# Conditioned layer with stick-breaking attention, window pooling and sixteen routed experts

A Trainium2 kernel in Tile, and a series of changes to it. Each change is traced through the code, then its result is given.

The kernel normalises and modulates 1024 tokens, then runs 32 attention units (`NPAIR` head pairs times `NT` query blocks) interleaved with projection and pooling work. In a unit, TensorE forms scores in `zz` PSUM tiles, ScalarE writes sigmoids into `E` and `N`, VectorE scans `N` into running products, and transposes feed the product with `V`. After the output projection and routing, sixteen experts run in turn: `load_group` streams weight groups through eleven `RAW` buffers, and `split_group` feeds the three `HR`/`LR` slots that `mm_split` reads by index. Blocks of up to 128 tokens take the main path and further tokens take the `tc.If` path; results are added into `ybuf` by indirect DMA until the last expert finishes the rows. Tile derives the semaphores from the recorded reads and writes, and `after` adds ordering edges.

## The inputs

The reference program's inputs, by name, type and shape:

~~~text
x: float32 [1, 1024, 1024]
c: float32 [1, 1024]
w_ada: float32 [1, 1024, 6144]
b_ada: float32 [1, 6144]
w_in: float32 [1, 1024, 2048]
w_pool: float32 [1, 4, 128, 128]
pool_scale: float32 [1, 512]
w_out: float32 [1, 1024, 1024]
ln1_g: float32 [1, 1024]
ln1_b: float32 [1, 1024]
w_router_group: float32 [1, 1024, 4]
b_router_group: float32 [1, 4]
w_router_expert: float32 [1, 1024, 16]
b_router_expert: float32 [1, 16]
w_gate: float32 [1, 16, 1024, 512]
w_up: float32 [1, 16, 1024, 512]
w_down: float32 [1, 16, 512, 1024]
ln2_g: float32 [1, 1024]
ln2_b: float32 [1, 1024]
~~~

## The kernel

This version passes the check below. Parts that the changes do not touch are left out, as marked.

~~~python
from contextlib import ExitStack
import numpy as np
import concourse.bass as bass
import concourse.tile as tile
from concourse import mybir
from concourse._compat import with_exitstack
F32 = mybir.dt.float32
F32R = mybir.dt.float32r
BF16 = mybir.dt.bfloat16
I32 = mybir.dt.int32
AF = mybir.ActivationFunctionType
OP = mybir.AluOpType
PSUM = bass.MemoryType.PSUM
DRAM = bass.MemoryType.DRAM
P = 128
S = 1024
D = 1024
NT = S // P
KC = D // P
HD = 64
HB = 64
PICK = (mybir.EngineType.Pool, lambda nc: nc.gpsimd)
HALF = (slice(0, HD), slice(HD, P))
TG = 2
NPAIR = 4
ALPHA = 2.0 ** 0.25
EPS = 1e-5
NE = 16
NCH = 24
GRP = 4
NG = NCH // GRP
NOTOK = 4096
NS = 2
ND = NE - NS
L2 = 1
L4 = 2
NB = 2
PY = 1
PT = 0.0
NFILL = 47
NSB = NFILL - 2
XN = "dppdpapp"
ADS = 1
XD = ()
SGD = 0
SGA = 1
WS = "vvvv"
PRE = 0
SPLIT = 800
NSP = 5
RB = 0
TB = 1
MT = 2
MP_ = 6
TURNS = (0, 13, 1, 12, 2, 11, 3, 10, 4, 9, 5, 8, 6, 7)
LS = 800
# ... lines 57 to 60 left out
BATCH = ((1, 0), (3, 2), (5, 4), (6, 6), (7, 7))
ADA = (0, 2, 4, 6, 8, 11, 14, 17, 20)
AB = 6
WB = 3
XA0 = 4
WO = (4, 8)
WOP = (1, 3, 5, 7)
WL = (0, 0)
ULV = ()
XL = ((), (), (4,), (5,), (6,), (), (7,), ())
ADA2 = 2
FILL = (3, "q1", "k1", 2, "q2", "k2", 1, "q3", 0, "k3")
FS = 720
FACT = (1, 3, 4, 5, 6, 7)
FL = 2
UP = tuple(range(8))
DN = tuple(range(7, -1, -1))
ORDERS = (UP, UP, DN, DN)
WINDOWS = (2, 4, 8, 16)
def row_bcast(ap, n, off=0):
    return bass.AP(tensor=ap.tensor, offset=ap.offset + off, ap=[[0, P], [1, n]])
@with_exitstack
def hybrid_layer(ctx: ExitStack, tc: tile.TileContext, x, c, w_ada, b_ada, w_qk, w_v, w_p, w_pool,
                 pool_scale, w_out, ln1_g, ln1_b, w_r, b_r, w_moe, ln2_g, ln2_b, eye, out):
    nc = tc.nc
    consts = ctx.enter_context(tc.tile_pool(name="consts", bufs=1))
    dram = ctx.enter_context(tc.tile_pool(name="dram", bufs=1, space=DRAM))
    pss = ExitStack()
    ps = pss.enter_context(tc.tile_pool(name="ps", bufs=2, space=PSUM))
    ybuf = dram.tile([S, D], F32, name="ybuf")
    u2d = dram.tile([S, D], F32, name="u2d")
    table = dram.tile([P * P, 2], F32, name="table")
    modrow = dram.tile([32, P], F32, name="modrow")
    nc.scalar.preload_act_table_set("sigmoid_and_others")
    diff = consts.tile([P, P], I32, name="diff")
    nc.gpsimd.iota(diff, pattern=[[1, P]], base=0, channel_multiplier=-1)
    ident = consts.tile([P, P], F32, name="ident")
    nc.sync.dma_start(ident, eye)
    tri = consts.tile([P, P], BF16, name="tri")
    nc.vector.tensor_scalar(tri, diff, 0.0, None, op0=OP.is_gt)
    maskb = consts.tile([P, P], F32, name="maskb")
    nc.vector.tensor_scalar(maskb, tri, 2.0e30, -1.0e30, op0=OP.mult, op1=OP.add)
    zcol = consts.tile([P, 1], F32, name="zcol")
    nc.gpsimd.memset(zcol, 0.0)
    cnt_i = consts.tile([P, 16], I32, name="cnt_i")
    nc.gpsimd.iota(cnt_i, pattern=[[-1, 16]], base=16, channel_multiplier=0)
    rcnt = consts.tile([P, 16], F32, name="rcnt")
    nc.vector.tensor_copy(rcnt, cnt_i)
    nc.vector.reciprocal(rcnt, rcnt)
    sg = consts.tile([P, D], F32, name="sg")
    nhalf = consts.tile([P, 1], F32, name="nhalf")
    nc.gpsimd.memset(nhalf, -0.5)
    mod = consts.tile([P, 48], F32, name="mod")
    bada = consts.tile([P, 48], F32, name="bada")
    nc.sync.dma_start(bada, b_ada)
    pscale = consts.tile([P, 4], F32, name="pscale")
    nc.sync.dma_start(pscale, pool_scale)
    def after(a, b, c=mybir.DependencyClass.NoSync):
        tc.add_manual_dep(b.ins, a.ins.name, mybir.DependencyInfo(c, mybir.DependencyReason.DATA), reason="order")
    def layer_norm_stats(src, st):
        bn = st.tile([P, 2, 6], F32, name="bn")
        for h in range(2):
            nc.vector.bn_stats(bn[:, h], src[:, h * 512:(h + 1) * 512])
        mv = st.tile([P, 2], F32, name="mv")
        nc.vector.bn_aggr(mv, bn.rearrange("p a b -> p (a b)"))
        rs = st.tile([P, 1], F32, name="rs")
# ... lines 127 to 130 left out
    hold = ctx.enter_context(tc.tile_pool(name="hold", bufs=1))
    arena = hold.tile([P, 4, D], F32, name="arena")
    mixT = hold.tile([P, KC, S], F32, name="mixT")
    if True:
        up = ph.enter_context(tc.tile_pool(name="up", side="right", bufs=1))
        uh = up.tile([P, KC, S], F32R, name="uh")
        ul = up.tile([P, KC, S], F32R, name="ul")
        wi = ph.enter_context(tc.tile_pool(name="wi", side="right", bufs=2))
        sgl = [None]
        def load_w(src, raw=None, m="av"):
            raw_first = raw is not None
            if raw is None:
                raw = wi.tile([P, KC, P], F32, name="wraw", bufs=1)
            nc.sync.dma_start(raw, src)
            h = wi.tile([P, KC, P], F32R, name="wh")
            if m[0] == "a":
                ih = nc.scalar.activation(h, raw, AF.Copy)
                if raw_first and SGA:
                    after(sgl[0], ih)
            elif m[0] == "v":
                nc.vector.tensor_copy(h, raw)
            else:
                nc.gpsimd.tensor_copy(h, raw)
            l = wi.tile([P, KC, P], F32R, name="wl")
            (nc.vector if m[1] == "v" else nc.gpsimd).tensor_sub(l, raw, h)
            return h, l
        def evac_q(q):
            return lambda p, cs: nc.scalar.activation(q[:, cs], p, AF.Copy, scale=HD ** -0.5)
        def evac_k(k):
            return lambda p, cs: nc.scalar.activation(k[:, cs], p, AF.Copy)
        Q, K = {}, {}
        def new_q(cpair):
            qk = qk1 if cpair % 2 else qk0
            Q[cpair] = qk.tile([P, S], F32, name="q")
            return evac_q(Q[cpair])
        def new_k(cpair):
            qk = qk1 if cpair % 2 else qk0
            K[cpair] = qk.tile([P, S], F32, name="k")
            return evac_k(K[cpair])
        def ada(d, wt):
            nc.sync.dma_start(wt, w_ada[d])
            nc.vector.tensor_tensor_reduce(wt, wt, sg, 1.0, bada[:, d:d + 1], op0=OP.mult, op1=OP.add,
                                           accum_out=mod[:, d:d + 1])
        with ExitStack() as p1:
            wvp = p1.enter_context(tc.tile_pool(name="wvp", side="right", bufs=1))
            wvl = wvp.tile([P, KC, 512], F32R, name="wvl")
            wvh = wvp.tile([P, KC, 512], F32R, name="wvh")
            def v_mm(pv, i, k):
                ts = slice(i * P, (i + 1) * P)
                nc.tensor.matmul(pv, uh[:, k, ts], wvh[:, k], start=k == 0, stop=False)
                nc.tensor.matmul(pv, uh[:, k, ts], wvl[:, k], start=False, stop=False)
                nc.tensor.matmul(pv, ul[:, k, ts], wvh[:, k], start=False, stop=k == KC - 1)
            def half_mm(k, n, zqk, pv):
                cs = slice(n * 512, (n + 1) * 512)
                for (h, l), o in ((wq, zqk[:, :512]), (wk, zqk[:, 512:])):
                    nc.tensor.matmul(o, h[:, k], uh[:, k, cs], start=k == 0, stop=False)
                    nc.tensor.matmul(o, h[:, k], ul[:, k, cs], start=False, stop=False)
                    nc.tensor.matmul(o, l[:, k], uh[:, k, cs], start=False, stop=k == KC - 1)
                for i in range(4):
                    v_mm(pv[i], 4 * n + i, k)
            def modulate(k, n):
                cs = slice(n * 512, (n + 1) * 512)
                s1, h1 = mod[:, 8 + k:9 + k], mod[:, k:k + 1]
                nc.scalar.activation(uh[:, k, cs], xT[:, k, cs], AF.Identity, bias=h1, scale=s1)
                nc.vector.tensor_scalar(xT[:, k, cs], xT[:, k, cs], s1, h1, op0=OP.mult, op1=OP.add)
                (nc.vector if (k, n) in ULV else nc.gpsimd).tensor_sub(ul[:, k, cs], xT[:, k, cs], uh[:, k, cs])
            def accumulators():
                zqk, zv = ps.tile([P, 1024], F32, name="zz"), ps.tile([P, 1024], F32, name="zz")
                return zqk, [ps.tile([P, 512], F32, name="mm") for _ in range(2)] + [zv[:, :512], zv[:, 512:]]
            xT = mixT
            with ExitStack() as p0:
                adap = p0.enter_context(tc.tile_pool(name="adap", bufs=AB))
                st = p0.enter_context(tc.tile_pool(name="st", bufs=3))
                cc = st.tile([P, KC], F32, name="cc", bufs=1)
                nc.sync.dma_start(cc, c)
                sc = st.tile([P, KC], F32, name="sc", bufs=1)
                nc.scalar.activation(sc, cc, AF.Sigmoid)
                nc.vector.tensor_mul(sc, sc, cc)
                cb = adap.tile([P, KC, P], F32, name="wada")
                nc.vector.tensor_copy(cb, sc[:, :, None].to_broadcast([P, KC, P]))
                pz = ps.tile([P, 1024], F32, name="zz")
# ... lines 212 to 217 left out
                def x_tile(i):
                    xt = arena[:, i] if i < 4 else adap.tile([P, D], F32, name="wada")
                    nc.sync.dma_start(xt, x[i * P:(i + 1) * P])
                    mean, rs = layer_norm_stats(xt, st)
                    nb = st.tile([P, 1], F32, name="nb")
# ... lines 223 to 229 left out
                    for g in range(2):
                        pt = ps.tile([P, 4, P], F32, name="tr")
# ... lines 232 to 243 left out
                def load_qk(r):
                    ww[r] = load_w(w_qk[r], adap.tile([P, KC, P], F32, name="wada"), WS[2 * r:2 * r + 2])
# ... lines 246 to 251 left out
                for k in range(KC):
                    wvr = adap.tile([P, 512], F32, name="wvr", bufs=WB)
                    nc.sync.dma_start(wvr, w_v[:, k])
                    if k == 0 and WL[0] == 1:
                        load_qk(0)
                    ada(8 + k, arena[:, k % 4] if k >= 4 else adap.tile([P, D], F32, name="wada"))
                    ada(k, adap.tile([P, D], F32, name="wada"))
                    for r in range(2):
                        if k == 0 and WL[r] == 2:
                            load_qk(r)
                    if k == 0:
                        wq, wk = ww[0], ww[1]
                    nc.scalar.activation(wvh[:, k], wvr, AF.Copy)
                    nc.gpsimd.tensor_sub(wvl[:, k], wvr, wvh[:, k])
                    nc.vector.tensor_scalar(mod[:, 8 + k:9 + k], mod[:, 8 + k:9 + k], 1.0, None, op0=OP.add)
# ... lines 267 to 270 left out
            V = ctx.enter_context(tc.tile_pool(name="vp", bufs=1)).tile([P, NPAIR, NT, P], F32, name="V")
            qk0 = low.enter_context(tc.tile_pool(name="qk0", bufs=1))
            qe, ke = new_q(0), new_k(0)
            def evacuate(n, zqk, pv):
                cs = slice(n * 512, (n + 1) * 512)
                qe(zqk[:, :512], cs)
                ke(zqk[:, 512:], cs)
                for i in range(4):
                    nc.scalar.activation(V[:, :, 4 * n + i], pv[i].rearrange("p (c t) -> p c t", c=NPAIR), AF.Copy)
            def load_f(f):
                return load_w(w_p[f] if isinstance(f, int) else w_qk[2 * int(f[1]) + (f[0] == "k")])
# ... lines 282 to 290 left out
        qk1 = low.enter_context(tc.tile_pool(name="qk1", bufs=1))
        ap = attn.enter_context(tc.tile_pool(name="ap", bufs=4))
        NN = [attn.enter_context(tc.tile_pool(name="n0", bufs=1)).tile([P, 2, S], F32, name="N0")]
        pps = ExitStack()
        pp = pps.enter_context(tc.tile_pool(name="pp", bufs=1))
        NN.append(pp.tile([P, 2, S], F32, name="N1"))
        ST = {}
        behind_av = [None]
        def s1(cp, i):
            nk = S - i * P
            ts = slice(i * P, (i + 1) * P)
            cuts = (0, nk) if nk <= 512 else (0, nk // 2, nk)
            zs = []
            for c0, c1 in zip(cuts, cuts[1:]):
                z = ps.tile([P, 2, 512], F32, name="zz")[:, :, :c1 - c0]
                mid = max(P, (c1 - c0) // 2)
                for a, b in ((0, mid), (mid, c1 - c0)):
                    if a == b:
                        continue
                    for hd, r in enumerate(HALF):
                        mm = nc.tensor.matmul(z[:, hd, a:b], Q[cp][r, ts], K[cp][r, i * P + c0 + a:i * P + c0 + b],
                                              start=True, stop=True)
                        if behind_av[0] is not None:
                            after(behind_av[0], mm)
                            behind_av[0] = None
                if c0 == 0:
                    nc.vector.tensor_tensor(z[:, :, :P], z[:, :, :P], maskb[:, None, :].to_broadcast([P, 2, P]), op=OP.min)
                zs.append((z, c0, c1))
            u = units.index((cp, i))
            ST[cp, i] = zs, arena[:, 2 * (u % 2):2 * (u % 2) + 2], NN[(u + 1) % 2 if u < 3 * NT else 0]
        def s1b(cp, i):
            nk = S - i * P
            zs, E, N = ST[cp, i]
            for z, c0, c1 in zs:
                n1 = min(c1, nk - 1)
                nc.scalar.activation(N[:, :, c0 + 1:n1 + 1], z[:, :, :n1 - c0], AF.Sigmoid, scale=-1.0)
                nc.scalar.activation(E[:, :, c0:c1], z, AF.Sigmoid)
        def s2(cp, i):
            nk = S - i * P
            zs, E, N = ST[cp, i]
            for hd in range(2):
                nc.vector.tensor_tensor_scan(N[:, hd, 1:nk], N[:, hd, 1:nk], zcol.to_broadcast([P, nk - 1]), 1.0,
                                             op0=OP.mult, op1=OP.add)
                nc.vector.tensor_mul(E[:, hd, 1:nk], E[:, hd, 1:nk], N[:, hd, 1:nk])
        def s4(cp, i):
            nb = NT - i
            E = ST.pop((cp, i))[1]
            ATs = [[], []]
            for hd in range(2):
                for g in range(0, nb, 4):
                    n = min(4, nb - g)
                    AT = ap.tile([P, 4, P], F32, name="AT", bufs=4)
                    ATs[hd].append(AT)
                    pt = ps.tile([P, 4, P], F32, name="tr")
                    for j in range(n):
                        nc.tensor.transpose(pt[:, j], E[:, hd, (g + j) * P:(g + j + 1) * P], ident)
                    nc.scalar.activation(AT[:, :n], pt[:, :n], AF.Copy)
            po = ps.tile([P, 512], F32, name="mm")
            for j in range(nb):
                for h in range(2):
                    mm = nc.tensor.matmul(po[h * HD:(h + 1) * HD, :P],
                                          V[:, cp, i + j, h * HD:(h + 1) * HD],
                                          ATs[h][j // 4][:, j % 4], start=j == 0, stop=j == nb - 1)
            behind_av[0] = mm
            nc.scalar.activation(mixT[:, cp, i * P:(i + 1) * P], po[:, :P], AF.Copy)
        def pool_group(g, wf):
            w = WINDOWS[g]
            pT = pp.tile([P, S], F32, name="pT")
            wpl = pp.tile([P, P], F32, name="wpl")
            nc.sync.dma_start(wpl, w_pool[:, g])
            yield from proj_steps(wf, lambda p, cs: nc.scalar.activation(pT[:, cs], p, AF.Copy))
            side.append(pool_tail(g, pT, wpl))
        def pool_tail(g, pT, wpl):
            w = WINDOWS[g]
            cur, step = pT, 1
            sa = mixT[:, 4 + g]
            nc.gpsimd.tensor_copy(sa[:, S - 1:], pT[:, S - 1:])
            while step < w:
                n2 = S - step
                for a in range(0, n2, 344):
                    b = min(a + 344, n2)
                    nc.gpsimd.tensor_add(sa[:, a:b], cur[:, a:b], cur[:, a + step:b + step])
                cur = sa
                step *= 2
                yield
            for a in range(0, S, 512):
                cs = slice(a, a + 512)
                b = min(a + 512, S - w)
                nc.gpsimd.tensor_scalar(sa[:, a:b], sa[:, a:b], 1.0 / w, None, op0=OP.mult)
                if b < a + 512:
# ... lines 381 to 384 left out
            for n in range(2):
                cs = slice(n * 512, (n + 1) * 512)
                pm = ps.tile([P, 512], F32, name="mm")
                nc.tensor.matmul(pm, wpl, sa[:, cs], start=True, stop=True)
                nc.scalar.activation(mixT[:, 4 + g, cs], pm, AF.Copy, scale=pscale[:, g:g + 1])
        side = []
        def proj_steps(wf, evac):
            h, l = wf
            for n in range(2):
                cs = slice(n * 512, (n + 1) * 512)
                po = ps.tile([P, 512], F32, name="mm")
                for k in range(KC):
                    nc.tensor.matmul(po, h[:, k], uh[:, k, cs], start=k == 0, stop=False)
                    nc.tensor.matmul(po, h[:, k], ul[:, k, cs], start=False, stop=False)
                    nc.tensor.matmul(po, l[:, k], uh[:, k, cs], start=False, stop=k == KC - 1)
                    if k == KC - 1:
                        evac(po, cs)
                    yield 3
        def fillers():
            seq = FILL
            wn = w_first
            for n, f in enumerate(seq):
                wf = wn
                if n + 1 < len(seq):
                    wn = load_f(seq[n + 1])
                if isinstance(f, int):
                    yield from pool_group(f, wf)
                else:
                    cp = int(f[1])
                    yield from proj_steps(wf, new_k(cp) if f[0] == "k" else new_q(cp))
        units = [(cp, i) for cp in range(NPAIR) for i in ORDERS[cp]]
        def step(u):
            if u < len(units):
                s1(*units[u])
            if u < 3 * NT:
                s1b(*units[u])
            if u:
                s2(*units[u - 1])
            if 3 * NT <= u < len(units):
                s1b(*units[u])
        fill = fillers()
        total = 10 * 48
        nfill = 3 * NT
        wsum = sum(NT - units[u][1] + 4 for u in range(nfill))
        done, acc = 0, 0.0
        for u in range(nfill):
            step(u)
            for r in range(2):
                d = 16 + ADA[8] + 2 * (u - ADA2) + r
                if u >= ADA2 and d < 48:
                    ada(d, mixT[:, 3 - r])
                if side and next(side[0], side) is side:
                    side.pop(0)
            acc += (NT - units[u][1] + 4) / wsum * total
            while done < acc:
                n = next(fill, None)
# ... lines 441 to 443 left out
            if u:
                s4(*units[u - 1])
        while side:
            if next(side[0], side) is side:
# ... lines 448 to 453 left out
        pt = ps.tile([P, 512], F32, name="tr")
        nc.tensor.transpose(pt[:32, :P], mod[:, 16:48], ident)
        rowsb = consts.tile([P, P], F32, name="rowsb")
        nc.scalar.activation(rowsb[:32], pt[:32, :P], AF.Copy)
        nc.sync.dma_start(modrow[:], rowsb[:32])
        pps.close()
        ph.close()
    vrow = [V[:, r].rearrange("p n t -> p (n t)") for r in range(NPAIR)]
    XG = [vrow[3], vrow[1], vrow[0]]
    G1R, SH2R, S2R, G2R = (row_bcast(modrow[:], D, r * D) for r in range(4))
    p3s = ExitStack()
    p3 = p3s.enter_context(tc.tile_pool(name="p3", side="right", bufs=1))
    wos = ExitStack()
    wo = wos.enter_context(tc.tile_pool(name="wo", side="right", bufs=1))
    woh = wo.tile([P, KC, D], F32R, name="woh")
    wol = wo.tile([P, KC, D], F32R, name="wol")
    rows = wo.tile([P, 5, D], F32, name="rows")
    g1, b1, sc2, h2, gate1 = (rows[:, r] for r in range(5))
    def load_wout(ks):
        for k in ks:
            wt = (vrow[0], vrow[1], sg)[k % 3]
            nc.sync.dma_start(wt, w_out[:, k])
            nc.scalar.activation(woh[:, k], wt, AF.Copy)
            (nc.gpsimd if k in WOP else nc.vector).tensor_sub(wol[:, k], wt, woh[:, k])
    load_wout(range(WO[0]))
    nc.sync.dma_start(gate1, G1R)
    nc.sync.dma_start(g1, row_bcast(ln1_g, D))
    nc.sync.dma_start(b1, row_bcast(ln1_b, D))
    nc.sync.dma_start(sc2, S2R)
    nc.sync.dma_start(h2, SH2R)
    rt = consts
    wr = rt.tile([P, KC, 32], F32, name="wr")
    T = rt.tile([P, P, 2], F32, name="T")
# ... lines 487 to 490 left out
    sel = rt.tile([P, 20], F32, name="sel")
    nc.vector.tensor_scalar(sel, sel_i, 0.0, None, op0=OP.is_equal)
    nc.sync.dma_start(wr, w_r)
    br = rt.tile([P, 20], F32, name="br")
    nc.sync.dma_start(br, row_bcast(b_r, 20))
    ones = rt.tile([P, P], BF16, name="ones")
    nc.vector.memset(ones, 1.0)
    w4i = rt.tile([P, 4], I32, name="w4i")
    nc.gpsimd.iota(w4i, pattern=[[-1, 4]], base=4, channel_multiplier=0)
    w4 = rt.tile([P, 4], F32, name="w4")
    nc.vector.tensor_copy(w4, w4i)
    L = rt.tile([P, NT, 20], F32, name="L")
    row_i = diff
    nc.gpsimd.iota(row_i, pattern=[[1, P]], base=0, channel_multiplier=0)
    turn_of = rt.tile([1, ND], F32, name="turn_of")
    for p, r in enumerate(TURNS):
        nc.gpsimd.memset(turn_of[:, p:p + 1], float(r))
    eidx = rt.tile([P, 16], F32, name="eidx")
    nc.vector.tensor_copy(eidx, row_i[:, :16])
    tok = rt.tile([P, 2], F32, name="tok")
    tok_i = rt.tile([P, 2], I32, name="tok_i")
# ... lines 512 to 514 left out
    pay = rt.tile([P, NT, 2, 2], F32, name="pay")
    for n, i in enumerate(ORDERS[3]):
        nc.gpsimd.iota(pay.bitcast(I32)[:, n, :, 0], pattern=[[0, 2]], base=i * P, channel_multiplier=1)
    slot = rt.tile([P, NT, 2], I32, name="slot")
    mcum = rt.tile([P, NT + 1, 16], BF16, name="mcum")
# ... lines 520 to 526 left out
    XR = [vrow[0], vrow[1], Q[2]]
    MH = [p3.tile([P, KC, P], F32R, name=f"mh{r}") for r in range(2)]
    ML = [p3.tile([P, KC, P], F32R, name="ml"), qk0.tile([P, KC, P], F32R, name="ml1", tag="k")]
    AX = sg
    order = ORDERS[3]
    def inv_std(var, scale):
        nc.vector.tensor_scalar(var, var, scale, EPS, op0=OP.mult, op1=OP.add)
        nc.gpsimd.tensor_tensor(var, var, nhalf, op=OP.pow)
    def square_sum(xt, nm):
        sq = p3.tile([P, 1], F32, name="sq", bufs=2)
        junk = p3.tile([P, D], BF16, name="junk")
        nc.scalar.activation(junk, xt, AF.Square, bias=nm, accum_out=sq)
        inv_std(sq, 1.0 / D)
        return sq
    def bn_sum(xt):
        bn = p3.tile([P, 2, 6], F32, name="bn")
        for h in range(2):
            nc.vector.bn_stats(bn[:, h], xt[:, h * 512:(h + 1) * 512])
        mv = p3.tile([P, 2], F32, name="mv", bufs=2)
        nc.vector.bn_aggr(mv, bn.rearrange("p a b -> p (a b)"))
        nc.vector.tensor_scalar(mv[:, 0:1], mv[:, 0:1], -1.0, None, op0=OP.mult)
        inv_std(mv[:, 1:2], 1.0)
        return mv[:, 0:1], mv[:, 1:2]
    def affine(xt, nm, rs, g, b, cut, order=lambda *a: None):
        v, p = slice(0, cut), slice(cut, D)
        order("d", nc.vector.scalar_tensor_tensor(xt[:, v], xt[:, v], nm, g[:, v], op0=OP.add, op1=OP.mult))
        nc.vector.scalar_tensor_tensor(xt[:, v], xt[:, v], rs, b[:, v], op0=OP.mult, op1=OP.add)
        order("p", nc.gpsimd.tensor_scalar(xt[:, p], xt[:, p], nm, rs, op0=OP.add, op1=OP.mult))
        nc.gpsimd.tensor_mul(xt[:, p], xt[:, p], g[:, p])
        nc.gpsimd.tensor_add(xt[:, p], xt[:, p], b[:, p])
    def wout_pre(n):
        ts = slice(order[n] * P, (order[n] + 1) * P)
        nc.sync.dma_start(XR[n % 3], x[ts])
        for ks in (slice(0, 3), slice(4, 8)):
            split_mix(n, ks)
    def split_mix(n, ks):
        ts = slice(order[n] * P, (order[n] + 1) * P)
        mh = MH[n % 2]
        nc.scalar.activation(mh[:, ks], mixT[:, ks, ts], AF.Copy)
        nc.vector.tensor_sub(ML[n % 2][:, ks], mixT[:, ks, ts], mh[:, ks])
    def wout_mm(n):
# ... lines 568 to 575 left out
        hs = p3.tile([P, 2], F32, name="hs", bufs=2)
        ks = (0, 1, 2, 4, 5, 6, 7, 3)
        for h in range(2):
            cs = slice(h * 512, (h + 1) * 512)
            pm = ps.tile([P, 512], F32, name="mm")
# ... lines 581 to 593 left out
        else:
            nm = p3.tile([P, 1], F32, name="nm", bufs=2)
# ... lines 596 to 598 left out
        sx = p3.tile([P, 1], F32, name="sx", bufs=2)
# ... lines 600 to 603 left out
        else:
            nm = p3.tile([P, 1], F32, name="nm", bufs=2)
# ... lines 606 to 610 left out
    def wout_tail(n):
# ... lines 612 to 614 left out
        for g in range(2):
            if n >= NT - 2:
                pt = ps.tile([P, KC, P], F32, name="zz")[:, :4]
            else:
                pt = ps.tile([P, 4, P], F32, name="tr")
# ... lines 620 to 625 left out
        pr = ps.tile([P, 512], F32, name="tr")
# ... lines 627 to 630 left out
        pr2 = ps.tile([P, 512], F32, name="tr")
# ... lines 632 to 636 left out
    def route(j0, j1):
# ... lines 638 to 640 left out
        t = lambda name, *sh, dt=F32: p3.tile([P, n, *sh], dt, name=f"{name}{n}", tag=f"r_{name}")
        X = mybir.AxisListType.X
        def first_max(v, k, m, oh):
            full = [P, n, k, 4]
            nc.vector.tensor_reduce(m, v, axis=X, op=OP.max)
            nc.vector.tensor_tensor(oh, v, m[:, :, :, None].to_broadcast(full), op=OP.is_equal)
            nc.vector.tensor_mul(oh, oh, w4[:, None, None, :].to_broadcast(full))
            km = t(f"km{k}", k)
            nc.vector.tensor_reduce(km, oh, axis=X, op=OP.max)
            nc.vector.tensor_tensor(oh, oh, km[:, :, :, None].to_broadcast(full), op=OP.is_equal)
# ... lines 651 to 660 left out
        M = M.rearrange("p n c g j -> p n c (g j)")
# ... lines 662 to 680 left out
        if last:
            junk = p3.tile([P, D], BF16, name="junk").bitcast(F32)
            MP = junk[:, 3 * P:3 * P + 64].rearrange("p (c e k) -> p c e k", c=2, e=16)
# ... lines 684 to 686 left out
        pr = ps.tile([P, 512], F32, name="tr")
# ... lines 688 to 693 left out
        R = p3.tile([P, D], BF16, name="junk").bitcast(F32)[:, :n * 16].rearrange("p (n e) -> p n e", e=16)
# ... lines 695 to 717 left out
    def rank_experts(m):
        pc = ps.tile([P, 512], F32, name="tr")
        nc.tensor.matmul(pc[:, :16], ones, m, start=True, stop=True)
        key = L[0:1, 0, :ND]
        g = p3.tile([P, D], BF16, name="junk").bitcast(F32)[0:1, :ND * ND].rearrange("p (a b) -> p a b", a=ND)
# ... lines 723 to 726 left out
    def by_place(out, v, g):
        full = [1, ND, ND]
        yield nc.vector.tensor_tensor(g, turn_of[:, :, None].to_broadcast(full), rank_of[:, None, :].to_broadcast(full),
                                op=OP.is_equal)
        nc.vector.tensor_mul(g, g, v[:, None, :].to_broadcast(full))
        with nc.allow_low_precision(reason="small integers"):
            nc.vector.tensor_reduce(out, g, axis=mybir.AxisListType.X, op=OP.add)
    placed = []
    def place(pr, junk, MP, M, i):
        t = lambda name, *sh, dt=F32: p3.tile([P, *sh], dt, name=name)
        X = mybir.AxisListType.X
# ... lines 738 to 745 left out
        if not placed:
            placed.append(ps.tile([P, 512], F32, name="mm")[:, :2 * P].rearrange("p (s c) -> p s c", c=2))
        acc = placed[0]
        B = junk[:, P:3 * P].rearrange("p (b c) -> p b c", b=NT)
# ... lines 750 to 761 left out
    NL, NH = 11, 3
    RAW = [arena[:, 2 * a:2 * a + 2].rearrange("p a (c n) -> p (a c) n", n=512) for a in range(2)]
    RAW += [mixT[:, 2 * a:2 * a + 2].rearrange("p a (c n) -> p (a c) n", n=512) for a in range(4)]
    def load_group(m):
        e, g = divmod(m, NG)
        gs = slice(g * GRP, (g + 1) * GRP)
        if e < NS:
            return nc.sync.dma_start(RAW[m % NL], w_moe[e, :, gs])
        r = nc.values_load(perm[0:1, e - NS:e - NS + 1], engines=[mybir.EngineType.SP], min_val=0, max_val=NE - 1)
        return nc.sync.dma_start(RAW[m % NL], w_moe[bass.ds(r, 1), :, gs].rearrange("o p c n -> (o p) c n"))
    FIRST_PLACED = min(a for n, a in BATCH if n == a)
# ... lines 773 to 776 left out
    def advance_queue(n):
        while n > 0 and queue:
            if next(queue[0], queue) is queue:
                queue.pop(0)
            n -= 1
# ... lines 782 to 813 left out
    ring = moe.enter_context(tc.tile_pool(name="ring", bufs=1))
    RAW += [ring.tile([P, GRP, 512], F32, name=f"raw{i}") for i in range(len(RAW), NL)]
    LR = [ring.tile([P, GRP, 512], F32R, name=f"LR{i}") for i in range(NH)]
    HR = [ring.tile([P, GRP, 512], F32R, name=f"HR{i}") for i in range(NH)]
    XA = [[ring.tile([P, KC, P], F32R, name=f"xa{a}{i}") for i in range(2)] for a in range(2)]
# ... lines 819 to 825 left out
    pc = ps.tile([P, 512], F32, name="tr")
    nc.tensor.matmul(pc[:, :16], ones, mcum[:, NT], start=True, stop=True)
    nc.vector.tensor_copy(cntf, pc[0:1, :16])
    cnt = consts.tile([1, 16], I32, name="cnt")
    nc.vector.tensor_copy(cnt, pc[0:1, :16])
    cntmax = consts.tile([1, 1], I32, name="cntmax")
    nc.vector.tensor_reduce(cntmax, pc[0:1, :16], axis=mybir.AxisListType.X, op=OP.max)
    nblk = consts.tile([1, 16], I32, name="nblk")
# ... lines 834 to 837 left out
    ps = ctx.enter_context(tc.tile_pool(name="ps2", bufs=2, space=PSUM))
    act = moe.enter_context(tc.tile_pool(name="act", bufs=2))
    xb = act.tile([P, KC, HB], F32, name="xb", bufs=1)
# ... lines 841 to 843 left out
    newest = {}
    def note(k, ins):
        newest[k] = ins
        return ins
# ... lines 848 to 858 left out
    TP = act.tile([P, 2, ND, 2], F32, name="TP", bufs=1)
    def slots(e, b, n):
        if e < NS:
            return Ti[:n, b * 16 + e, 0:1], T[:n, b * 16 + e, 1:2]
        return TP.bitcast(I32)[:n, b, e - NS, 0:1], TP[:n, b, e - NS, 1:2]
    def pick(e):
        r = nc.values_load(perm[0:1, e - NS:e - NS + 1], engines=[PICK[0]], min_val=0, max_val=NE - 1)
        src = Ti.rearrange("p (b e) c -> p b e c", e=16)[:, 0:2, bass.ds(r, 1)]
        PICK[1](nc).tensor_copy(TP.bitcast(I32)[:, :, e - NS:e - NS + 1], src)
    def gather(e, b, rows=P):
        return nc.gpsimd.indirect_dma_start(
            out=XG[2 if b else e % 2][:rows], out_offset=None, in_=u2d[:],
            in_offset=bass.IndirectOffsetOnAxis(ap=slots(e, b, rows)[0], axis=0),
            bounds_check=S - 1, oob_is_err=False)
    def prep(e):
        h, l = XA[e % 2]
        for g in range(2):
            pt = ps.tile([P, 4, P], F32, name="tr")
            for j in range(4):
                nc.tensor.transpose(pt[:, j], XG[e % 2][:, (4 * g + j) * P:(4 * g + j + 1) * P], ident)
            gs = slice(4 * g, 4 * g + 4)
            note("a", nc.scalar.activation(h[:, gs], pt, AF.Copy))
            note("d", nc.vector.tensor_sub(l[:, gs], pt, h[:, gs]))
    def prep_tail():
        for g in range(2):
            pt = ps.tile([P, 4, HB], F32, name="tr")
            for j in range(4):
                nc.tensor.transpose(pt[:, j], XG[2][:HB, (4 * g + j) * P:(4 * g + j + 1) * P], ident[:HB, :HB])
            note("a", nc.scalar.activation(xb[:, 4 * g:4 * g + 4], pt, AF.Copy))
    def fold(t, src):
        nc.scalar.activation(t, src[HB:], AF.Copy)
        nc.vector.tensor_add(t, t, src[:HB])
        return t
    def behind(k, ins):
        if k in newest:
            after(newest[k], ins)
    stores = []
    def fin_stats(i, y):
        if i in FACT:
            nm, var = mod[:, i:i + 1], mod[:, 8 + i:9 + i]
            junk = act.tile([P, D], F32, name="y", bufs=1)
# ... lines 900 to 902 left out
        bn = act.tile([P, 2, 6], F32, name="bn")
# ... lines 904 to 908 left out
    def fin_rs(i, nm, var):
# ... lines 910 to 917 left out
        return nm, rs, nb
    def fin_out(i, y, nm, rs, nb):
        v, p = slice(0, FS), slice(FS, D)
        behind("d", nc.vector.scalar_tensor_tensor(y[:, v], y[:, v], nm, gb[:, 0, v], op0=OP.add, op1=OP.mult))
        nc.vector.scalar_tensor_tensor(y[:, v], y[:, v], rs, gb[:, 1, v], op0=OP.mult, op1=OP.add)
        behind("a", nc.scalar.activation(y[:, p], y[:, p], AF.Identity, bias=nb, scale=rs))
        nc.gpsimd.tensor_mul(y[:, p], y[:, p], gb[:, 0, p])
        nc.gpsimd.tensor_add(y[:, p], y[:, p], gb[:, 1, p])
        stores.append(nc.sync.dma_start(out[i * P:(i + 1) * P], y))
    YT = [RAW[9 + a].rearrange("p (r a) n -> p r (a n)", r=2)[:, r] for a in range(2) for r in range(2)]
# ... lines 928 to 940 left out
    def expert(e, n_e):
# ... lines 942 to 952 left out
        def raw(g, j):
            return RAW[(NG * e + g) % NL][:, j]
        def mm_split(o, xh, xl, s, j, first, end):
            tick()
            h, l = HR[s % NH][:, j], LR[s % NH][:, j]
            nc.tensor.matmul(o, xh, h, start=first, stop=False)
            nc.tensor.matmul(o, xh, l, start=False, stop=False)
            nc.tensor.matmul(o, xl, h, start=False, stop=end)
        def split_ahead(s):
            if s + NH < NE * NSP:
                split_group(s + NH)
        def mm_pair(o, x, w, k, n):
            q = HALF[k % 2]
            nc.tensor.matmul(o[q], x, w, start=k < 2, stop=k >= n - 2)
        def whole_of_ybuf(ins):
            for o in sent[-1]:
                after(o, ins, mybir.DependencyClass.Sync)
        def rest(t):
            if not last:
                return
            if t == 0:
                nc.sync.dma_start(gb[:, 0], row_bcast(ln2_g, D))
                nc.sync.dma_start(gb[:, 1], row_bcast(ln2_b, D))
                for i in range(NT):
                    whole_of_ybuf(nc.sync.dma_start(YT[i], ybuf[i * P:(i + 1) * P]))
            if t == 1:
                for b in range(2):
                    whole_of_ybuf(nc.gpsimd.indirect_dma_start(
                        out=XG[2 if b else e % 2][:cnts[b]], out_offset=None, in_=ybuf[:],
                        in_offset=bass.IndirectOffsetOnAxis(ap=slots(e, b, cnts[b])[0], axis=0),
                        bounds_check=S - 1, oob_is_err=False))
        bulk, ticks = iter(final(YT)), [0]
        def tick():
            ticks[0] += 1
            n = ticks[0] - BS1
            if last and n >= 0 and n % BR1 == 0:
                next(bulk, None)
        def gate_up(half, mid=None):
            pg = ps.tile([P, 512], F32, name="mm", bufs=6)
            for k in range(KC):
                s = NSP * e + 2 * half + k // GRP
                mm_split(pg, xa_h[:, k], xa_l[:, k], s, k % GRP, k == 0, k == KC - 1)
                if mid and k in mid:
                    mid[k]()
                if k % GRP == GRP - 1:
                    split_ahead(s)
            return pg
        def gate_up_tail(half):
            pg = ps.tile([P, 512], F32, name="mm", bufs=6)
            for k in range(KC):
                mm_pair(pg, xb[:, k], raw(2 * half + k // GRP, k % GRP), k, KC)
            return pg
        def gated(b, pg):
            n = cnts[b]
            s = act.tile([P, 512], F32, name="silut" if b else "silu")[:n]
            if n == HB:
                pg = fold(s, pg)
            note("a", nc.scalar.activation(s[:, :256], pg[:, :256], AF.Silu))
            note("d", nc.vector.tensor_mul(s[:, :256], s[:, :256], pg[:, 256:]))
            return s
        def turn(b, s):
            n = cnts[b]
            pt = ps.tile([P, 2, P], F32, name="tr")
            for j in range(2):
                nc.tensor.transpose(pt[:, j, :n], s[:, j * P:(j + 1) * P], ident[:n, :n])
            if b == 0 and not hts[0]:
                hh = act.tile([P, 2, 2, P], F32R, name="hs")
                note("a", nc.scalar.activation(hh[:, 0], pt, AF.Copy))
                note("d", nc.vector.tensor_sub(hh[:, 1], pt, hh[:, 0]))
            else:
                hh = act.tile([P, 2, P], F32, name="hh", bufs=4)[:, :, :n]
                note("a", nc.scalar.activation(hh, pt[:, :, :n], AF.Copy))
            hts[b].append(hh)
        pys = [[], []]
        whole = slice(0, 512)
        parts = [((0, whole), (1, whole))] * 2
        def down(b, g):
            for dh in range(2):
                if g == 0:
                    pys[b].append(ps.tile([P, 512], F32, name="mm", bufs=6))
                for f in range(2):
                    k, w = 2 * g + f, raw(4 + g, 2 * f + dh)
                    if b:
                        mm_pair(pys[b][dh], hts[b][g][:, f], w, k, 4)
                    elif g == 0:
                        hs = hts[0][0]
                        mm_split(pys[0][dh], hs[:, 0, f], hs[:, 1, f], NSP * e + 4, 2 * f + dh, k == 0, False)
                    else:
                        tick()
                        nc.tensor.matmul(pys[b][dh], hts[b][g][:, f], w, start=k == 0, stop=k == 3)
        prev = []
        ys_ = {}
        def new_y(b):
            ys_[b] = ytail if b else act.tile([P, D], F32, name="y", bufs=1)
        def finish(b):
# ... lines 1048 to 1051 left out
            bn = act.tile([P, 4, 6], F32, name="bn4")[:n]
            for (dh, cs), py in zip(parts[b], pys[b]):
                ys = slice(dh * 512 + cs.start, dh * 512 + cs.stop)
                if n == HB:
                    nc.scalar.activation(y[:n, ys], py[HB:], AF.Copy, scale=gate)
                    nc.vector.scalar_tensor_tensor(y[:n, ys], py[:HB], gate, y[:n, ys], op0=OP.mult, op1=OP.add)
                    nc.vector.tensor_mul(y[:n, ys], y[:n, ys], g2row[:n, ys])
# ... lines 1059 to 1063 left out
            mv = act.tile([P, 2], F32, name="mv")[:n]
# ... lines 1065 to 1069 left out
        def emit(b):
            if last:
                return finish(b)
            n = cnts[b]
            y = ys_[b]
            gate = slots(e, b, n)[1]
            for (dh, cs), py in zip(parts[b], pys[b]):
                ys = slice(dh * 512 + cs.start, dh * 512 + cs.stop)
                if n == HB:
                    nc.scalar.activation(y[:n, ys], py[HB:], AF.Copy, scale=gate)
                    nc.vector.scalar_tensor_tensor(y[:n, ys], py[:HB], gate, y[:n, ys], op0=OP.mult, op1=OP.add)
                    nc.vector.tensor_mul(y[:n, ys], y[:n, ys], g2row[:n, ys])
                else:
                    nc.vector.scalar_tensor_tensor(y[:n, ys], py[:, cs], gate, g2row[:n, ys], op0=OP.mult, op1=OP.mult)
        def send(b):
            n = cnts[b]
            sc = nc.gpsimd.indirect_dma_start(
                out=out if last else ybuf[:], out_offset=bass.IndirectOffsetOnAxis(ap=slots(e, b, n)[0], axis=0),
                in_=ys_[b][:n], in_offset=None, bounds_check=S - 1, oob_is_err=False,
                **({} if last else dict(compute_op=OP.add)))
            for o in stores if last else ():
                after(o, sc, mybir.DependencyClass.Sync)
            for o in sent[-1]:
                after(o, sc, mybir.DependencyClass.Sync)
            for o in prev:
                tc.declare_no_dep(sc.ins, o.ins, reason="tokens of one expert are distinct")
            prev.append(sc)
        rest(0)
        pa0 = gate_up(0)
        a0 = gated(0, pa0)
        pa1 = gate_up(1, {MT: lambda: turn(0, a0)})
        a1 = gated(0, pa1)
        with tc.If(n_e > P):
# ... lines 1103 to 1105 left out
            pb1 = gate_up_tail(1)
            turn(1, b0)
            b1 = gated(1, pb1)
        newest.clear()
        rest(1)
        refill(range(NG * e, NG * e + 4))
        if not last:
            prep(e + 1)
        turn(0, a1)
        down(0, 0)
        split_ahead(NSP * e + 4)
# ... lines 1117 to 1123 left out
        with tc.If(n_e > P):
            turn(1, b1)
# ... lines 1126 to 1132 left out
    def refill(ms):
        for m in ms:
            if m + NL < NE * NG:
                load_group(m + NL)
# ... lines 1137 to 1142 left out
    ytail = act.tile([P, D], F32, name="ytail", bufs=1)
    nc.gpsimd.memset(ytail, 0.0)
    for e in range(NE):
        src = cnt[0:1, e:e + 1] if e < NS else cntp[0:1, e - NS:e - NS + 1]
        n_e = nc.values_load(src, min_val=0, max_val=S)
        if e == 0:
            scratch = act.tile([P, D], F32, name="y", bufs=1)[0:1, :2 * ND * ND].rearrange("p (r a b) -> p r a b", r=2, a=ND)
# ... lines 1150 to 1154 left out
    def overflow(e, b, done=None):
        idx = act.tile([P, 1], I32, name="oidx", bufs=1)
        gate = act.tile([P, 1], F32, name="ogate", bufs=1)
        col = bass.ds(b * 16 + e, 1)
        nc.vector.tensor_copy(idx, Ti[:, col, 0])
        nc.vector.tensor_copy(gate, T[:, col, 1])
        if done is not None:
            nc.vector.memset(idx[done], NOTOK)
        xo = XG[0]
        nc.gpsimd.indirect_dma_start(out=xo, out_offset=None, in_=u2d[:],
                                     in_offset=bass.IndirectOffsetOnAxis(ap=idx[:, 0:1], axis=0),
                                     bounds_check=S - 1, oob_is_err=False)
        for g in range(NG):
            nc.sync.dma_start(RAW[g], w_moe[bass.ds(e, 1), :, g * GRP:(g + 1) * GRP].rearrange("o p c n -> (o p) c n"))
        xf = XG[2].rearrange("p (k t) -> p k t", t=P)
        for g in range(2):
            pt = ps.tile([P, 4, P], F32, name="tr")
            for j in range(4):
                nc.tensor.transpose(pt[:, j], xo[:, (4 * g + j) * P:(4 * g + j + 1) * P], ident)
            nc.scalar.activation(xf[:, 4 * g:4 * g + 4], pt, AF.Copy)
        hT = XG[1][:, :512].rearrange("p (f t) -> p f t", t=P)
        for half in range(2):
            pg = ps.tile([P, 512], F32, name="mm", bufs=6)
            for k in range(KC):
                nc.tensor.matmul(pg, xf[:, k], RAW[2 * half + k // GRP][:, k % GRP], start=k == 0, stop=k == KC - 1)
            sg_ = act.tile([P, 256], F32, name="silu")
            nc.scalar.activation(sg_, pg[:, :256], AF.Silu)
            nc.vector.tensor_mul(sg_, sg_, pg[:, 256:])
            pt = ps.tile([P, 2, P], F32, name="tr")
# ... lines 1184 to 1186 left out
        y = act.tile([P, D], F32, name="y", bufs=1)
        for dh in range(2):
            cs = slice(dh * 512, (dh + 1) * 512)
            py = ps.tile([P, 512], F32, name="mm", bufs=6)
# ... lines 1191 to 1246 left out
_INS = ["x", "c", "w_ada", "b_ada", "w_qk", "w_v", "w_p", "w_pool", "pool_scale", "w_out", "ln1_g", "ln1_b",
        "w_r", "b_r", "w_moe", "ln2_g", "ln2_b", "eye"]
def kernel(**inputs):
# ... lines 1250 to 1254 left out
    for name in _INS:
        a = lay[name]
        arrays[f"in_{name}_dram"] = a
        args.append(nc.dram_tensor(f"in_{name}_dram", a.shape, mybir.dt.from_np(a.dtype), kind="ExternalInput").ap())
    args.append(nc.dram_tensor("out_0_dram", (S, D), F32, kind="ExternalOutput").ap())
# ... lines 1260 to 1264 left out
~~~

## The check

Each version is built for the chip and then run in the instruction-level simulator with its race detector on. The run must end, and the outputs must be finite and agree with the reference within bounds. A version can fail by a data race (a PSUM bank conflict among them), a semaphore race, a deadlock, NaN or inf, wrong values, a read of memory that it has not written, or a refusal by the build. The simulator fills memory that was never written with NaN and refuses most reads of bytes that still belong to an earlier tile. Tile gives a tile its slot at its first write; tiles of one tag take their slots in the order in which the code first writes them, while other ready work may be reordered; a deadlock over slots is found when the kernel is built.

## Change 1, to the kernel above

~~~diff
--- before.py
+++ after.py
@@ -47,7 +47,7 @@
 WS = "vvvv"
 PRE = 0
 SPLIT = 800
-NSP = 5
+NSP = 4
 RB = 0
 TB = 1
 MT = 2
@@ -63,7 +63,7 @@
 AB = 6
 WB = 3
 XA0 = 4
-WO = (4, 8)
+WO = (0, 5, 8)
 WOP = (1, 3, 5, 7)
 WL = (0, 0)
 ULV = ()
~~~

The change lowers `NSP` from 5 to 4 and replaces the pair `WO = (4, 8)` by the triple `(0, 5, 8)`. Two things are to be checked: whether the `HR` and `LR` slots named by `NSP * e + 4` in `down` hold expert `e`'s first down-projection group when read, and whether every chunk of `woh` and `wol` is written before the output projection reads it.

`mm_split` reads `HR[s % NH][:, j], LR[s % NH][:, j]` with `NH = 3`. Each expert uses five indices: four from `s = NSP * e + 2 * half + k // GRP` in `gate_up`, and `NSP * e + 4` in `down(0, 0)`. With `NSP = 4` that fifth index is 4e+4, which is also the first index of expert e+1. Sixteen experts read 80 split groups, but `s + NH < NE * NSP` admits only 64 indices.

Follow the shared slot. After `down(0, 0)`, `split_ahead(NSP * e + 4)` calls `split_group(4e+7)`, which fills slot (4e+7) % 3 = (4e+4) % 3. Expert e+1 reads that slot as index 4e+4 for the first four chunks of `gate_up(0)`, and reads index 4e+7 itself for the last four of `gate_up(1)`. Two different weight groups come from one. For e = 15, index 64 is never filled, so `down(0, 0)` multiplies by slot 1, last filled for index 61. Tile orders every access; only the contents are wrong.

`load_wout(range(WO[0]))` now loads no chunk. The calls for the other chunks are not printed, and the first place already spoils the experts' outputs.

Verdict: it gives wrong values.

Result: the version gave wrong values.

~~~text
output 0 (1, 1024, 1024): relative error 7.995e-01 (under 2e-2 is asked for); farthest at (0, 71, 214): -82.78522491455078 for 67.91061401367188
~~~

## Change 2, to the kernel above

~~~diff
--- before.py
+++ after.py
@@ -98,8 +98,10 @@
     nc.sync.dma_start(ident, eye)
     tri = consts.tile([P, P], BF16, name="tri")
     nc.vector.tensor_scalar(tri, diff, 0.0, None, op0=OP.is_gt)
-    maskb = consts.tile([P, P], F32, name="maskb")
-    nc.vector.tensor_scalar(maskb, tri, 2.0e30, -1.0e30, op0=OP.mult, op1=OP.add)
+    maskb = consts.tile([P, P], BF16, name="maskb")
+    nc.vector.tensor_scalar(maskb, tri, -1.0, 1.0e30, op0=OP.add, op1=OP.mult)
+    identb = consts.tile([P, P], BF16, name="identb")
+    nc.vector.tensor_scalar(identb, diff, 0.0, None, op0=OP.is_equal)
     zcol = consts.tile([P, 1], F32, name="zcol")
     nc.gpsimd.memset(zcol, 0.0)
     cnt_i = consts.tile([P, 16], I32, name="cnt_i")
~~~

The change makes `maskb` a BF16 tile holding `(tri - 1) * 1e30` and adds a BF16 tile `identb` built from `diff`. Two things are to be checked: whether `s1`'s `op=OP.min` against `maskb` leaves every score where `tri` is 1 unchanged, and whether `identb` reads `diff` before the later iota through `row_i` rewrites it.

`tri` is 1 where `diff`, the key column minus the query row, is above 0, and 0 elsewhere. The new `maskb` is `(tri + -1.0) * 1.0e30`: 0 at allowed positions and about -1e30 at masked ones. The replaced formula gave +1e30 at allowed positions. `s1` still applies `op=OP.min` to `z[:, :, :P]` whenever `c0 == 0`.

A minimum against +1e30 returns the score; a minimum against 0 returns 0 for every positive score. So in the first 128 columns of all 32 units each positive allowed score is clamped. `s1b` then writes 0.5 into `E` there and into `N` one column later, and the scan in `s2` multiplies the wrong `N` into every later column of that row. BF16 is not at fault: -1e30 is within its range, and masked positions still give sigmoid 0.

`identb` reads `diff` directly after `tri`. The iota through `row_i = diff` comes much later in the code, and Tile holds that write behind the earlier reads of the same tile. `identb` is correct and has no reader. The attention weights are wrong through the clamp alone.

Verdict: it gives wrong values.

Result: the version gave wrong values.

~~~text
output 0 (1, 1024, 1024): relative error 1.280e-01 (under 2e-2 is asked for); farthest at (0, 618, 543): 56.78507614135742 for -45.1236572265625
~~~

## Change 3, to the kernel above

~~~diff
--- before.py
+++ after.py
@@ -332,6 +332,7 @@
                 nc.vector.tensor_tensor_scan(N[:, hd, 1:nk], N[:, hd, 1:nk], zcol.to_broadcast([P, nk - 1]), 1.0,
                                              op0=OP.mult, op1=OP.add)
                 nc.vector.tensor_mul(E[:, hd, 1:nk], E[:, hd, 1:nk], N[:, hd, 1:nk])
+        evn = [0]
         def s4(cp, i):
             nb = NT - i
             E = ST.pop((cp, i))[1]
@@ -344,7 +345,11 @@
                     pt = ps.tile([P, 4, P], F32, name="tr")
                     for j in range(n):
                         nc.tensor.transpose(pt[:, j], E[:, hd, (g + j) * P:(g + j + 1) * P], ident)
-                    nc.scalar.activation(AT[:, :n], pt[:, :n], AF.Copy)
+                    evn[0] += 1
+                    if evn[0] % 2 or cp == NPAIR - 1:
+                        nc.scalar.activation(AT[:, :n], pt[:, :n], AF.Copy)
+                    else:
+                        nc.vector.tensor_copy(AT[:, :n], pt[:, :n])
             po = ps.tile([P, 512], F32, name="mm")
             for j in range(nb):
                 for h in range(2):
~~~

The change counts the attention-transpose evacuations in `s4` and, except for the last pair, moves every second one from ScalarE to VectorE. Two things are to be checked: whether each `AT` and `tr` slot is reused only after its readers finish, whichever engine evacuated it, and whether the VectorE copies can be ordered among `s1`, `s2` and the `behind_av` edge without a cycle.

A `tr` tile is written by up to four transposes and read by one evacuating copy; an `AT` tile is written by that copy and read by the `po` matmuls. `tr` has two slots and `AT` four, and a unit writes four tiles of each when `nb` exceeds 4, otherwise two. The third `tr` tile's first transpose waits for the copy that frees one of the two slots, and the fifth `AT` copy waits for the matmuls that read an earlier `AT`. Tile records the reader with its engine, so both waits hold for ScalarE and VectorE. Each `tr` tile fills its own 2 KiB bank, so the two engines read different banks, which the Trainium skill's PSUM page allows.

In code order VectorE gets the minimum of `s1(u)`, the scans of `s2(u-1)`, the copies of `s4(u-1)`, then the minimum of `s1(u+1)`. The copies need transposes of `E` after `s2(u-1)`. The last `po` matmul of u-1 needs the copies, and `behind_av` places the first score matmul of u+1 after it. Its `zz` slot is freed by `s1b` of an earlier unit. Every edge leads forward, so no cycle closes, and an F32 copy keeps the values.

Verdict: it passes the check.

Result: the version passed the check.

## Change 4, to the kernel above

~~~diff
--- before.py
+++ after.py
@@ -1015,13 +1015,8 @@
             pt = ps.tile([P, 2, P], F32, name="tr")
             for j in range(2):
                 nc.tensor.transpose(pt[:, j, :n], s[:, j * P:(j + 1) * P], ident[:n, :n])
-            if b == 0 and not hts[0]:
-                hh = act.tile([P, 2, 2, P], F32R, name="hs")
-                note("a", nc.scalar.activation(hh[:, 0], pt, AF.Copy))
-                note("d", nc.vector.tensor_sub(hh[:, 1], pt, hh[:, 0]))
-            else:
-                hh = act.tile([P, 2, P], F32, name="hh", bufs=4)[:, :, :n]
-                note("a", nc.scalar.activation(hh, pt[:, :, :n], AF.Copy))
+            hh = act.tile([P, 2, P], F32, name="hh", bufs=4)[:, :, :n]
+            note("a", nc.scalar.activation(hh, pt[:, :, :n], AF.Copy))
             hts[b].append(hh)
         pys = [[], []]
         whole = slice(0, 512)
@@ -1034,9 +1029,6 @@
                     k, w = 2 * g + f, raw(4 + g, 2 * f + dh)
                     if b:
                         mm_pair(pys[b][dh], hts[b][g][:, f], w, k, 4)
-                    elif g == 0:
-                        hs = hts[0][0]
-                        mm_split(pys[0][dh], hs[:, 0, f], hs[:, 1, f], NSP * e + 4, 2 * f + dh, k == 0, False)
                     else:
                         tick()
                         nc.tensor.matmul(pys[b][dh], hts[b][g][:, f], w, start=k == 0, stop=k == 3)
~~~

The change drops the split `hs` path, so every `turn` writes an F32 `hh` tile and `down(0, 0)` multiplies it directly with the raw weights. Two things are to be checked: whether four `hh` slots suffice for all tiles live across both `tc.If` blocks and the next expert, and whether the `RAW` group behind `raw(4, ...)` stays unrefilled until `down(0, 0)` has read it.

The `hh` tag has `bufs=4`. One expert now writes at most four such tiles: from `a0` at `MT` inside `gate_up(1, ...)`, from `b0` in the first `tc.If`, from `a1`, and from `b1` in the second. The next expert's first `hh` reuses the slot of `a0`, whose readers are the matmuls of `down(0, 0)`, earlier in the code. Each later reuse likewise waits on a `down` call of the expert before. No four tiles wait on a fifth, so the slots suffice.

`raw(4, ...)` is `RAW[(6e+4) % 11]`, an F32 buffer like `hh`. `refill(range(NG * e, NG * e + 4))` precedes `down(0, 0)` but reloads only the buffers of groups 6e to 6e+3, distinct from 6e+4 modulo 11. The next group that `load_group` puts into that buffer is 6e+15. The kernel above already reads `raw(4, ...)` later than this, in `down(1, 0)`, so that load has to stand after both calls, and Tile holds it behind the matmuls that read the buffer.

The sums stay whole: k runs 0 to 3 over g and f, with `start=k == 0` and `stop=k == 3` on each `pys[0]` bank. `tick()` still runs four times in `down(0, 0)`. Index 5e+4 of `HR` and `LR` merely loses its reader, leaving the slot rotation unchanged.

Verdict: it passes the check.

Result: the version passed the check.

## Change 5, to the kernel above

~~~diff
--- before.py
+++ after.py
@@ -98,8 +98,10 @@
     nc.sync.dma_start(ident, eye)
     tri = consts.tile([P, P], BF16, name="tri")
     nc.vector.tensor_scalar(tri, diff, 0.0, None, op0=OP.is_gt)
-    maskb = consts.tile([P, P], F32, name="maskb")
-    nc.vector.tensor_scalar(maskb, tri, 2.0e30, -1.0e30, op0=OP.mult, op1=OP.add)
+    maskb = consts.tile([P, P], BF16, name="maskb")
+    nc.vector.tensor_scalar(maskb, tri, -1.0, 1.0e30, op0=OP.add, op1=OP.mult)
+    identb = consts.tile([P, P], BF16, name="identb")
+    nc.vector.tensor_scalar(identb, diff, 0.0, None, op0=OP.is_equal)
     zcol = consts.tile([P, 1], F32, name="zcol")
     nc.gpsimd.memset(zcol, 0.0)
     cnt_i = consts.tile([P, 16], I32, name="cnt_i")
@@ -309,12 +311,13 @@
                         continue
                     for hd, r in enumerate(HALF):
                         mm = nc.tensor.matmul(z[:, hd, a:b], Q[cp][r, ts], K[cp][r, i * P + c0 + a:i * P + c0 + b],
-                                              start=True, stop=True)
+                                              start=True, stop=c0 > 0 or a > 0)
                         if behind_av[0] is not None:
                             after(behind_av[0], mm)
                             behind_av[0] = None
-                if c0 == 0:
-                    nc.vector.tensor_tensor(z[:, :, :P], z[:, :, :P], maskb[:, None, :].to_broadcast([P, 2, P]), op=OP.min)
+                    if c0 + a == 0:
+                        for hd in range(2):
+                            nc.tensor.matmul(z[:, hd, :P], identb, maskb, start=False, stop=True)
                 zs.append((z, c0, c1))
             u = units.index((cp, i))
             ST[cp, i] = zs, arena[:, 2 * (u % 2):2 * (u % 2) + 2], NN[(u + 1) % 2 if u < 3 * NT else 0]
~~~

The change applies the score mask by accumulating an `identb` by `maskb` matmul onto `z`, replacing the VectorE minimum. Two things are to be checked: whether the written-bits of `z[:, hd, :P]` are still set when that matmul executes, with no other `start=True` in the bank between, and whether adding `maskb` preserves allowed scores and makes masked scores large and negative.

`z` comes from a `[P, 2, 512]` F32 tile, so each `hd` has one 2 KiB bank. For `c0 == 0` and `a == 0` the score matmul has `start=True, stop=False` and writes columns 0 to `mid`, where `mid` is at least `P`. That sets the written-bits of `z[:, hd, :P]`. The other head's `start=True` lies between, but in the other bank. The two mask matmuls follow inside the same `(a, b)` pass, with `start=False, stop=True`.

The next chunk's `start=True` in the same bank comes after them; Tile serialises same-bank accesses of one tile, and matmuls complete in program order. The Trainium skill's PSUM page says `first_mm` clears bits and not data, so the masked columns survive it. Chunks with `c0 > 0` or `a > 0` keep `stop=True` and get no mask. Columns `P` to `mid` of the first score matmul are now written by no matmul with `stop=True` before the next chunk; the same page says that the flag for the last matmul of a group has no observable effect on hardware.

`identb` is 1 where `diff` is 0, so its product with `maskb` is `maskb` itself; every entry is finite, so the zero products make no NaN. Allowed positions gain 0 and keep their score. Masked ones become about -1e30, for which `s1b` gives `E` = 0 and `N` = 1.

Verdict: it passes the check.

Result: the version passed the check.

## Change 6, to the kernel above

~~~diff
--- before.py
+++ after.py
@@ -1106,14 +1106,13 @@
             pb1 = gate_up_tail(1)
             turn(1, b0)
             b1 = gated(1, pb1)
+            turn(1, b1)
         newest.clear()
-        rest(1)
         refill(range(NG * e, NG * e + 4))
         if not last:
             prep(e + 1)
         turn(0, a1)
         down(0, 0)
-        split_ahead(NSP * e + 4)
         down(0, 1)
         new_y(1)
         new_y(0)
@@ -1122,7 +1121,6 @@
         emit(0)
         send(0)
         with tc.If(n_e > P):
-            turn(1, b1)
             down(1, 0)
             down(1, 1)
             emit(1)
~~~

The change moves `turn(1, b1)` into the first `tc.If` block and removes the calls `rest(1)` and `split_ahead(NSP * e + 4)`. Two things are to be checked: whether every group that `mm_split` reads, including `NSP * e + 4 + NH`, is still written into `HR` and `LR` beforehand, and whether `XG` holds the `ybuf` rows that the last expert's `finish` needs.

`mm_split` reads slot `s % NH` with `NH = 3`, and `split_ahead(s)` fills index s+3. With `NSP = 5`, the four calls left in `gate_up` use s = 5e to 5e+3 and fill 5e+3 to 5e+6. The deleted call used s = 5e+4 and filled 5e+7, which is index 5(e+1)+2: the first four chunks of the next expert's `gate_up(1)`.

Slot (5e+7) % 3 equals (5e+4) % 3. Its last writer is `split_group(5e+4)`, the group for expert e's `down(0, 0)`. The fills between, 5e+5, 5e+6, 5e+8 and 5e+9, go to the other two slots. So experts 1 to 15 multiply those chunks by the previous expert's down-projection group. The bytes are written and ordered, so nothing is refused; the values are wrong.

`rest(1)` holds the only printed gather from `ybuf` into `XG`, and it acts only for the last expert. Without it `XG` lacks the rows named for `finish`: a second fault, met only at expert 15, after the first has spoiled expert 1. Moving `turn(1, b1)` is harmless, since `b1` is computed just before it and `hh` has four slots.

Verdict: it gives wrong values.

Result: the version gave wrong values.

~~~text
output 0 (1, 1024, 1024): relative error 6.889e-01 (under 2e-2 is asked for); farthest at (0, 978, 494): 66.32008361816406 for -53.475643157958984
~~~

## Change 7, to the kernel above

~~~diff
--- before.py
+++ after.py
@@ -348,11 +348,10 @@
             po = ps.tile([P, 512], F32, name="mm")
             for j in range(nb):
                 for h in range(2):
-                    mm = nc.tensor.matmul(po[h * HD:(h + 1) * HD, :P],
-                                          V[:, cp, i + j, h * HD:(h + 1) * HD],
-                                          ATs[h][j // 4][:, j % 4], start=j == 0, stop=j == nb - 1)
-            behind_av[0] = mm
-            nc.scalar.activation(mixT[:, cp, i * P:(i + 1) * P], po[:, :P], AF.Copy)
+                    nc.tensor.matmul(po[h * HD:(h + 1) * HD, :P],
+                                     V[:, cp, i + j, h * HD:(h + 1) * HD],
+                                     ATs[h][j // 4][:, j % 4], start=j == 0, stop=j == nb - 1)
+            nc.vector.tensor_copy(mixT[:, cp, i * P:(i + 1) * P], po[:, :P])
         def pool_group(g, wf):
             w = WINDOWS[g]
             pT = pp.tile([P, S], F32, name="pT")
@@ -416,11 +415,9 @@
         def step(u):
             if u < len(units):
                 s1(*units[u])
-            if u < 3 * NT:
-                s1b(*units[u])
-            if u:
+            if 0 < u <= len(units):
                 s2(*units[u - 1])
-            if 3 * NT <= u < len(units):
+            if u < len(units):
                 s1b(*units[u])
         fill = fillers()
         total = 10 * 48
~~~

The change evacuates `po` on VectorE, stops setting `behind_av`, and always issues `s2` of the previous unit before `s1b` of the current one. Two things are to be checked: whether the `zz` and `mm` slots can all be released without the `behind_av` edge, and whether `s1b` overwrites `E` and `N` only after the earlier unit's `s2` and transposes have read them.

`zz` and `mm` have two slots each. A `zz` tile's last readers are the sigmoids of `s1b(u)` on ScalarE; a `po` tile's reader is now one VectorE copy, which waits for the `po` matmuls. `behind_av` stays `[None]`, so `s1` adds no edge. That edge only ordered TensorE work, and its absence closes no circle. `s1b(u-1)` frees `zz` for `s1(u)`; the minimum of `s1(u)` and then `s2(u-1)` follow on VectorE; `s1b(u)` comes next. Each step waits on earlier code. A new `mm` tile waits until an earlier one is evacuated; a projection tile may stay open across `s4`, but `po` is evacuated within `s4` itself, so one of the two slots is always freed by earlier code.

`E` is `arena[:, 2 * (u % 2):2 * (u % 2) + 2]`, shared with unit u-2. The printed loop calls `s4(u-2)` in iteration u-1, before `step(u)`, so Tile holds the write of `E` behind those transposes. For u below 24, `N` alternates between the two `NN` tiles, and its last user, `s2(u-2)`, ran in `step(u-1)`. From u = 24 all units use `NN[0]`, as unit 23 does, and `s2(u-1)` stands before `s1b(u)` in `step`. The bound `u <= len(units)` still admits `s2` for unit 31. `tensor_copy` moves `po` to `mixT` in F32 unchanged.

Verdict: it passes the check.

Result: the version passed the check.
